# Moving the forget-gate cumulative sum out of the recurrence stream, moving the bonus weight tile earlier, and refining the build-time cost estimate for Vector work

A Trainium2 kernel in Tile, reviewed for correctness before it was run.

## The reference

~~~python
import jax, jax.numpy as jnp
from jax import lax
import numpy as np
D_MODEL = 1024
BATCH = 1
SEQ = 512
DEPTH = 1
CHUNK = 64
N_META = 16
HEAD_DIM = 64
D_RW = D_MODEL // 2
H_RW = D_RW // HEAD_DIM
D_FX = D_MODEL // 2
H_FX = D_FX // HEAD_DIM
LORA_W = 64
LORA_A = 64
LORA_G = 128
D_FF = 4 * D_MODEL
QBLK = 128
C_RW = 3 * D_RW + LORA_W + LORA_A + LORA_G
C_FX = 3 * D_FX + H_FX
C_GATE = 2 * D_MODEL
C_IN = C_RW + C_FX + C_GATE
NORM_EPS = 1e-6
GN_EPS = 64e-5
DECAY_OFFSET = 0.5
kernel_name = "rwkv7_fox_gated_hybrid_trunk"
def rmsnorm(x, g):
    xf = x.astype(jnp.float32)
    y = xf * lax.rsqrt(jnp.mean(xf * xf, axis=-1, keepdims=True) + NORM_EPS)
    return (y * g.astype(jnp.float32)).astype(x.dtype)
def token_shift(f):
    return jnp.pad(f, ((0, 0), (1, 0), (0, 0)))[:, :-1]
def wkv7_scan(r, w, k, v, a, b):
    Bn, Ln, Hn, Nn = r.shape
    s0 = jnp.zeros((Bn, Hn, Nn, Nn), jnp.float32)
    xs = tuple(jnp.moveaxis(t, 1, 0) for t in (r, w, k, v, a, b))
    def step(S, inp):
        rt, wt, kt, vt, at, bt = inp
        sa = jnp.einsum('bhij,bhj->bhi', S, at)
        S = S * wt[:, :, None, :] + sa[..., None] * bt[:, :, None, :] + vt[..., None] * kt[:, :, None, :]
        yt = jnp.einsum('bhij,bhj->bhi', S, rt)
        return S, yt
    _, y = lax.scan(step, s0, xs)
    return jnp.moveaxis(y, 0, 1)
def rwkv7_branch(feat, mu, w0, w_lora_up, a0, a_lora_up, g_lora_up, k_k, k_a, r_k, lnx_g, lnx_b):
    Bn, Ln, _ = feat.shape
    f = feat.astype(jnp.float32)
    f = f + mu * (token_shift(f) - f)
    r, k, v, wd, ad, gd = jnp.split(
        f, [D_RW, 2 * D_RW, 3 * D_RW, 3 * D_RW + LORA_W, 3 * D_RW + LORA_W + LORA_A], axis=-1)
    w_log = -jax.nn.softplus(-(w0 + jnp.tanh(wd) @ w_lora_up)) - DECAY_OFFSET
    decay = jnp.exp(-jnp.exp(w_log))
    a = jax.nn.sigmoid(a0 + ad @ a_lora_up)
    g = jax.nn.sigmoid(gd) @ g_lora_up
    hv = lambda t: t.reshape(Bn, Ln, H_RW, HEAD_DIM)
    kk = hv(k * k_k)
    kk = kk / jnp.maximum(jnp.sqrt(jnp.sum(kk * kk, axis=-1, keepdims=True)), 1e-12)
    k = k * (1.0 + (a - 1.0) * k_a)
    a_h = hv(a)
    y = wkv7_scan(hv(r), hv(decay), hv(k), hv(v), -kk, kk * a_h)
    mean = jnp.mean(y, axis=-1, keepdims=True)
    var = jnp.mean(jnp.square(y - mean), axis=-1, keepdims=True)
    y = (y - mean) * lax.rsqrt(var + GN_EPS)
    y = y.reshape(Bn, Ln, D_RW) * lnx_g + lnx_b
    bonus = jnp.sum(hv(r) * hv(k) * r_k, axis=-1, keepdims=True) * hv(v)
    return (y + bonus.reshape(Bn, Ln, D_RW)) * g
def head_rmsnorm(t, g):
    tf = t.astype(jnp.float32)
    return tf * lax.rsqrt(jnp.mean(tf * tf, axis=-1, keepdims=True) + NORM_EPS) * g
def fox_branch(feat, b_f, q_gain, k_gain):
    Bn, Ln, _ = feat.shape
    q, k, v, fl = jnp.split(feat, [D_FX, 2 * D_FX, 3 * D_FX], axis=-1)
    q = head_rmsnorm(q.reshape(Bn, Ln, H_FX, HEAD_DIM), q_gain)
    k = head_rmsnorm(k.reshape(Bn, Ln, H_FX, HEAD_DIM), k_gain)
    v = v.reshape(Bn, Ln, H_FX, HEAD_DIM)
    log_f = jax.nn.log_sigmoid(fl.astype(jnp.float32) + b_f)
    Lp = -(-Ln // QBLK) * QBLK
    pad = Lp - Ln
    q = jnp.pad(q, ((0, 0), (0, pad), (0, 0), (0, 0)))
    k = jnp.pad(k, ((0, 0), (0, pad), (0, 0), (0, 0)))
    v = jnp.pad(v, ((0, 0), (0, pad), (0, 0), (0, 0)))
    F = jnp.cumsum(jnp.pad(log_f, ((0, 0), (0, pad), (0, 0))), axis=1)
    F = jnp.transpose(F, (0, 2, 1))
    kpos = jnp.arange(Lp)
    scale = HEAD_DIM ** -0.5
    def block(i):
        start = i * QBLK
        qb = lax.dynamic_slice_in_dim(q, start, QBLK, axis=1)
        Fq = lax.dynamic_slice_in_dim(F, start, QBLK, axis=2)
        logits = jnp.einsum('bqhd,bkhd->bhqk', qb, k).astype(jnp.float32) * scale
        logits = logits + (Fq[..., None] - F[:, :, None, :])
        qpos = start + jnp.arange(QBLK)
        mask = kpos[None, :] <= qpos[:, None]
        p = jax.nn.softmax(jnp.where(mask, logits, -jnp.inf), axis=-1)
        return jnp.einsum('bhqk,bkhd->bqhd', p.astype(v.dtype), v)
    out = lax.map(block, jnp.arange(Lp // QBLK))
    out = jnp.moveaxis(out, 0, 1).reshape(Bn, Lp, D_FX)
    return out[:, :Ln]
def setup_inputs(seed: int = 0) -> dict:
    key = jax.random.key(seed)
    ks = jax.random.split(key, 26)
    nrm = lambda k, shape, s: jax.random.normal(k, shape, jnp.float32) * s
    L = DEPTH
    return {
        "x": nrm(ks[0], (BATCH, SEQ, D_MODEL), 1.0),
        "meta": nrm(ks[1], (N_META, D_MODEL), 1.0),
        "norm_mix": 1.0 + nrm(ks[2], (L, D_MODEL), 0.02),
        "w_in": nrm(ks[3], (L, D_MODEL, C_IN), D_MODEL ** -0.5),
        "b_gate": nrm(ks[4], (L, C_GATE), 0.1),
        "b_f": 1.0 + nrm(ks[5], (L, H_FX), 0.5),
        "tm_mu": jax.random.uniform(ks[6], (L, C_RW), jnp.float32),
        "w0": jax.random.uniform(ks[7], (L, D_RW), jnp.float32, -4.0, 1.0),
        "w_lora_up": nrm(ks[8], (L, LORA_W, D_RW), LORA_W ** -0.5),
        "a0": nrm(ks[9], (L, D_RW), 0.1),
        "a_lora_up": nrm(ks[10], (L, LORA_A, D_RW), LORA_A ** -0.5),
        "g_lora_up": nrm(ks[11], (L, LORA_G, D_RW), LORA_G ** -0.5),
        "k_k": 0.85 + nrm(ks[12], (L, D_RW), 0.05),
        "k_a": 1.0 + nrm(ks[13], (L, D_RW), 0.05),
        "r_k": nrm(ks[14], (L, H_RW, HEAD_DIM), 0.1),
        "lnx_g": 1.0 + nrm(ks[15], (L, D_RW), 0.02),
        "lnx_b": nrm(ks[16], (L, D_RW), 0.02),
        "q_gain": 1.0 + nrm(ks[17], (L, HEAD_DIM), 0.02),
        "k_gain": 1.0 + nrm(ks[18], (L, HEAD_DIM), 0.02),
        "w_out_rw": nrm(ks[19], (L, D_RW, D_MODEL), D_RW ** -0.5),
        "w_out_fx": nrm(ks[20], (L, D_FX, D_MODEL), D_FX ** -0.5),
        "w_o": nrm(ks[21], (L, D_MODEL, D_MODEL), D_MODEL ** -0.5),
        "norm_mlp": 1.0 + nrm(ks[22], (L, D_MODEL), 0.02),
        "w_up": nrm(ks[23], (L, D_MODEL, D_FF), D_MODEL ** -0.5),
        "w_down": nrm(ks[24], (L, D_FF, D_MODEL), D_FF ** -0.5),
    }
def reference(x, meta, norm_mix, w_in, b_gate, b_f, tm_mu, w0, w_lora_up, a0, a_lora_up,
              g_lora_up, k_k, k_a, r_k, lnx_g, lnx_b, q_gain, k_gain, w_out_rw, w_out_fx,
              w_o, norm_mlp, w_up, w_down):
    Bn = x.shape[0]
    meta_b = jnp.broadcast_to(meta.astype(x.dtype)[None], (Bn, N_META, D_MODEL))
    h = jnp.concatenate([meta_b, x], axis=1)
    for l in range(DEPTH):
        u = rmsnorm(h, norm_mix[l])
        proj = u @ w_in[l]
        feat_rw = proj[..., :C_RW]
        feat_fx = proj[..., C_RW:C_RW + C_FX]
        gates = jax.nn.sigmoid((proj[..., C_RW + C_FX:] + b_gate[l]).astype(jnp.float32))
        y_rw = rwkv7_branch(feat_rw, tm_mu[l], w0[l], w_lora_up[l], a0[l], a_lora_up[l],
                            g_lora_up[l], k_k[l], k_a[l], r_k[l], lnx_g[l], lnx_b[l])
        y_fx = fox_branch(feat_fx, b_f[l], q_gain[l], k_gain[l])
        merged = gates[..., :D_MODEL] * (y_rw @ w_out_rw[l]) + gates[..., D_MODEL:] * (y_fx @ w_out_fx[l])
        h = h + (merged @ w_o[l]).astype(h.dtype)
        z = rmsnorm(h, norm_mlp[l])
        h = h + (jnp.square(jax.nn.relu(z @ w_up[l])) @ w_down[l]).astype(h.dtype)
    return h[:, N_META:]
_drawn_inputs = setup_inputs
def setup_inputs(seed=0):
    import zlib
    import numpy as np
    out = dict(_drawn_inputs(seed))
    spreads = {}
    factors = {'norm_mix': 3.954,
     'b_gate': 3.612,
     'a0': 4.921,
     'k_k': 64.0,
     'k_a': 3.592,
     'lnx_g': 186.686,
     'lnx_b': 196.254,
     'q_gain': 38.164,
     'k_gain': 38.022,
     'norm_mlp': 12.945}
    for name, (base, spread) in spreads.items():
        noise = np.random.default_rng([zlib.crc32(name.encode()), seed]).standard_normal(out[name].shape)
        drawn = base * np.exp(spread * noise) if base else spread * noise
        out[name] = __import__('jax').numpy.asarray(drawn.astype(out[name].dtype))
    for name, factor in factors.items():
        out[name] = (out[name] * factor).astype(out[name].dtype)
    return out
~~~

## The kernel before

This version passed the check below.

Parts that the change does not touch are left out, as marked.

~~~python
import bisect
import math
from contextlib import ExitStack, nullcontext
import concourse.bass as bass
import concourse.tile as tile
from concourse import mybir
from concourse._compat import with_exitstack
F32 = mybir.dt.float32
F32R = mybir.dt.float32r
BF16 = mybir.dt.bfloat16
I32 = mybir.dt.int32
AF = mybir.ActivationFunctionType
ALU = mybir.AluOpType
AX = mybir.AxisListType
PSUM = bass.MemoryType.PSUM
DRAM = bass.MemoryType.DRAM
T = 528
NM = 16
S = 512
TP = 576
PADT = TP - T
NCH = 9
HT = T // 2
KB = 8
CDEC = math.exp(-0.5)
SLICES = (4, 4, 4, 4)
FIRST = (0, 4, 8, 12)
SLOTS = ("L0", "L1", "bkT", "Bm")
C_MU = 0
C_W0 = 14
C_A0 = 18
C_KK = 22
C_KA = 26
C_RK = 30
C_LG = 34
C_LB = 38
C_QG = 42
C_KG = 43
C_BG = 44
C_BF = 60
C_GN = 61
C_FL = 69
N_PAR = C_FL + 64
B_LORA = 0
B_GD = 1
B_PAIR = 2
B_GATE = 2 + 24
def bc(ap, dim, n):
    shape = list(ap.shape)
    shape.insert(dim, n)
    return ap.unsqueeze(dim).to_broadcast(shape)
class Clock:
    SLACK = 0.15
    HOP = 0.15
    RATE = {"DVE": (0.18, 1.06e-3), "Activation": (0.25, 0.85e-3), "Pool": (0.30, 2.1e-3)}
    def __init__(self, nc):
# ... lines 57 to 61 left out
        self.spans, self.w, self.r, self.free, self.rings = {}, {}, {}, {}, {}
    def last(self, name):
        return max(self.w.get(name, 0.0), self.r.get(name, 0.0))
    def ring(self, tag, n, bufs):
        ring = self.rings.get(tag, [])
        return max([self.last(ring[j]) for j in range(len(ring) - bufs, len(ring) - bufs + n) if 0 <= j < len(ring)] + [0.0])
    def ready(self, *aps):
        return max([self.w.get(a.tensor.name, 0.0) for a in aps] + [0.0])
    def book(self, eng, at, cost):
        sp = self.spans.setdefault(eng, [])
        for j in range(max(bisect.bisect_left(sp, (at, at)) - 1, 0), len(sp)):
            if sp[j][0] - at >= cost or (self.urgent and sp[j][0] > at):
                break
            at = max(at, sp[j][1])
        bisect.insort(sp, (at, at + cost))
        return at
    def read(self):
        new = self.nc.cur_bb.bb.instructions[self.seen:]
        self.seen += len(new)
        for x in new:
            outs = [o.bass_ap for o in x.outs if hasattr(o, "bass_ap")]
            ins = [o.bass_ap for o in x.ins if hasattr(o, "bass_ap")]
            if not outs:
                continue
            for o in outs:
                t = o.tensor
                if hasattr(t, "cap_key") and t.name not in self.free:
                    ring, n = self.rings.setdefault(str(t.cap_key).rsplit("_", 2)[0], []), t.tag_meta.bufs
                    self.free[t.name] = self.last(ring[-n]) if len(ring) >= n else 0.0
                    ring.append(t.name)
            names = [a.tensor.name for a in ins]
            out = outs[0].tensor.name
            eng = "Pool" if out.startswith("wlo") else str(x.engine).split(".")[-1]
            def cols(a):
                return math.prod(n for _, n in a.ap[1:])
            deps = max([self.w.get(n, 0.0) for n in names] + [self.free.get(out, 0.0)])
            if eng == "PE":
                n = cols(outs[0])
                rows, width = x.tile_size
                if ins[0].dtype == F32R:
                    cost = n / 2400 + 0.013
                else:
# ... lines 104 to 106 left out
                    cost += 0.1
                self.pe = end = max(self.pe, deps) + cost
            else:
                size = max([cols(a) for a in outs + (ins if "Reduce" in str(x.opcode) else [])])
                if eng in self.RATE and "DMA" not in str(x.opcode):
                    fixed, per = self.RATE[eng]
                    end = self.book(eng, max(deps, self.last(out)), fixed + per * size) + fixed + per * size
                else:
                    cost = 0.3 + size * 128 * 4 / 2.0e5
                    end = self.book("DMA", max(deps, self.last(out)), cost) + cost + 2.0
            for o in outs:
                self.w[o.tensor.name] = max(self.w.get(o.tensor.name, 0.0), end + self.HOP)
            for n in names:
                self.r[n] = max(self.r.get(n, 0.0), end + self.HOP)
class Event:
    done = False
class Turns:
    ROOM = {0: 0.0, 1: 0.8, 2: 1.5, 3: 1.5, 4: 2.5, 8: 0.5}
# ... lines 125 to 130 left out
    def run(self):
        ck = self.clock
        while self.streams:
            times = []
            for s in self.streams:
                w = s[3]
                times.append(0.0 if w is None else (0.0 if w.done else math.inf) if isinstance(w, Event) else w())
            at = next((i for i, t in enumerate(times) if t + self.ROOM[self.streams[i][0]] <= ck.pe + ck.SLACK), None)
            if at is None:
                at = min(range(len(times)), key=lambda i: times[i])
                assert times[at] < math.inf, "no stream can go on"
                ck.pe = max(ck.pe, times[at])
# ... lines 143 to 151 left out
def kernel_body(ctx, tc, ht, x, win, par, cst, gain, lora, wout, wo, wup, wdn, out, dbg=None):
    nc = tc.nc
    dbg = dbg or {}
    mm = nc.tensor.matmul
    act = nc.scalar.activation
    V, G, A = nc.vector, nc.gpsimd, nc.scalar
    def dump(name, ap):
        if name in dbg:
            nc.sync.dma_start(dbg[name], ap)
    cp = ctx.enter_context(tc.tile_pool(name="cp", bufs=1))
    wp = ctx.enter_context(tc.tile_pool(name="wp", bufs=2))
    dr = ctx.enter_context(tc.tile_pool(name="dr", bufs=1, space=DRAM))
    cs = cp.tile([128, 544], F32, name="cs")
    pr = cp.tile([128, N_PAR], F32, name="pr")
    ident, ones_blk, tmask, cmask = (cs[:, 128 * i:128 * i + 128] for i in range(4))
    mask16 = cs[:, 512:]
    pr1 = cp.tile([128, 14], F32, name="pr1")
    prh = cp.tile([128, 4, 4], F32, name="prh")
    qg8 = cp.tile([128, 1], F32, name="qg8")
    eps = cp.tile([128, 1], F32, name="eps")
    even = cp.tile([128, 2], F32, name="even")
    smask = cp.tile([128, NCH, 64], BF16, name="smask")
    def rsqrt(x, pool, tag, shape, iters=3):
        y = pool.tile(shape, F32, name=tag + "y", tag=tag + "y")
        w = pool.tile(shape, F32, name=tag + "w", tag=tag + "w")
# ... lines 177 to 187 left out
    def load_h(src, low, tag, bufs):
        raw = wp.tile([128, 512], F32, name=tag + "raw", bufs=bufs[0])
        asked.append(nc.sync.dma_start(raw, src))
        hi = wp.tile([128, 512], F32R, name=tag + "hi", bufs=bufs[1])
        lo = wp.tile([128, 512], F32R, name=tag + "lo", bufs=bufs[2])
# ... lines 193 to 198 left out
    def after(ins, prev):
        tc.add_manual_dep(ins.ins, prev.ins.name, mybir.DependencyInfo(mybir.DependencyClass.NoSync, mybir.DependencyReason.DATA),
                          reason="one accumulation at a time")
    table = {"tanh": [], "pin": None}
    def tanh(*args, **kw):
        x = act(*args, func=AF.Tanh, **kw)
        table["tanh"].append(x)
        return x
    def pinned(prev):
        if table["tanh"] or table["pin"] is None:
            p = nc.scalar.preload_act_table_set("natural_log_exp_and_others")
            after(p, prev)
            for x in table["tanh"]:
                after(p, x)
            table["tanh"], table["pin"] = [], p
        return table["pin"]
    def split(hi, lo, x):
        return A.copy(hi, x), V.tensor_tensor(lo, x, hi.bitcast(F32), ALU.subtract)
    def passes(w, x):
        return ((w[0], x[0]), (w[0], x[1]), (w[1], x[0]))
    yp = ctx.enter_context(tc.tile_pool(name="yp", bufs=1))
    kp = ctx.enter_context(tc.tile_pool(name="kp", bufs=1))
    ps = ctx.enter_context(tc.tile_pool(name="ps", bufs=2, space=PSUM))
    gates_d = [dr.tile([128, S], F32, name=f"gd{i}") for i in range(16)]
    ys = {}
    quarters = [[wdn[i][256 * c:256 * c + 256] for c in range(8)] for i in range(4)]
    with ExitStack() as st:
        up = st.enter_context(tc.tile_pool(name="up", bufs=1))
        def ppj(tag):
            return ps.tile([128, 512], F32, name="pj", tag=tag, bufs=2 if tag == "pj" else 1)
        def psm(name="psm"):
            return ps.tile([128, 512], F32, name=name, tag="sm", bufs=4)
        uhi, ulo = (up.tile([128, KB, TP], F32R, name=name)[:, :, PADT:] for name in ("uhi", "ulo"))
        U = (uhi, ulo)
        SEQ = ((NM, T),)
        rp = st.enter_context(tc.tile_pool(name="rp", bufs=1))
        def tshift(blk, dst, tag="tm"):
            tm = rp.tile([128, 1 + T], F32, name="tm", tag=tag)
            V.memset(tm[:, 0:1], 0.0)
            def evac(po, sl):
                act(tm[:, sl.start + 1:sl.stop + 1], po, AF.Copy, scale=pr[:, C_MU + blk:C_MU + blk + 1])
                return V.scalar_tensor_tensor(dst[:, sl], po, pr1[:, blk:blk + 1], tm[:, sl], ALU.mult, ALU.add)
            return evac
        V.memset(eps, 1e-6)
        tiny = rp.tile([128, 1], F32, name="tiny")
        primed, last = {}, {}
        ck = Clock(nc)
        nc.scalar.preload_act_table_set("natural_log_exp_and_others")
        lhi = up.tile([128, 2, T], F32R, name="lhi")
        llo = up.tile([128, 2, T], F32R, name="llo")
        fF = kp.tile([8, T], F32, name="fF", tag="Bm", bufs=2)
        fF_d = dr.tile([8, T], F32, name="fF_d")
        f0 = kp.tile([8, T], F32, name="f0", tag="L0", bufs=2)
        f1 = kp.tile([8, T], F32, name="f1", tag="L1", bufs=2)
        lfs = [rp.tile([128, TP], F32, name=f"lf{i}", tag=("okk", "orr")[i]) for i in range(2)]
        lf, gf = (x[:, :T] for x in lfs)
        with tc.tile_pool(name="xp", bufs=2) as xp:
            ones = xp.tile([128, 128], F32, name="ones", bufs=1)
            V.memset(ones, 1.0)
            xt = [yp.tile([128, KB, HT], F32, name=f"xt{t}", tag=("y_rw", "y_fx")[t]) for t in range(2)]
            nc.sync.dma_start(pr, par)
            for c in range(4):
                nc.sync.dma_start(xt[0][:, 2 * c:2 * c + 2, :].rearrange("p a b -> p (a b)"), ht[0, c])
            raws = []
            for blk in (B_LORA, B_GD, B_PAIR + 3):
# ... lines 264 to 266 left out
                for j in range(2):
                    raw = wp.tile([128, 512], F32, name="wraw", bufs=4)
# ... lines 269 to 271 left out
            ohi, olo = ([xp.tile([128, 512], F32R, name=f"{name}{i}", bufs=1) for i in range(4)] for name in ("ohi", "olo"))
            primed[B_PAIR + 3] = [[wp.tile([128, 512], F32R, name=name, bufs=4) for name in ("whi", "wlo")] for j in range(2)]
# ... lines 274 to 276 left out
            wf = xp.tile([128, KB, 32], F32, name="wf", bufs=1)
            pick = xp.tile([128, 8], F32, name="pick", bufs=1)
# ... lines 279 to 281 left out
            part = [xp.tile([128, HT], F32, name=f"part{i}", bufs=1) for i in range(3)]
            rss = [xp.tile([128, HT], F32, name="rs", bufs=2) for t in range(2)]
# ... lines 284 to 286 left out
            def rest(i):
                V.tensor_tensor(olo[i], raws[i], ohi[i].bitcast(F32), ALU.subtract)
            def square(t, c):
                sqs[t, c] = sq = xp.tile([128, 2, HT], F32, name="sq", bufs=4)
                act(sq, xt[t][:, chunks[c], :], AF.Square)
            def group(po, c, k, a, b):
                g = 2 * (c % 2) + k
                mm(po[32 * g:32 * g + 32], a, b, start=c < 2, stop=c > 1)
            def gate(t, c):
                for k in range(2):
                    group(col[t][1], c, k, wf[:, 2 * c + k, :], xt[t][:, 2 * c + k, :])
            def root(t):
                act(rss[t], col[t][0], AF.Ln, bias=eps, scale=1.0 / 1024 / (1, 32)[t])
# ... lines 300 to 313 left out
            ET = mybir.EngineType
# ... lines 315 to 397 left out
        y_rw = yp.tile([128, 4, S], F32, name="y_rw")
        y_fx = yp.tile([128, 4, S], F32, name="y_fx")
# ... lines 400 to 412 left out
        fp = st.enter_context(tc.tile_pool(name="fp", bufs=1))
        Tt = rp.tile([128, NCH, 2, 64], F32, name="Tt")
# ... lines 415 to 434 left out
        def fetch(job):
# ... lines 436 to 438 left out
            for j in range(2):
                raw = wp.tile([128, 512], F32, name="wraw", bufs=4)
# ... lines 441 to 443 left out
        def convert(job, raws):
# ... lines 445 to 447 left out
            for raw in raws:
                hi = wp.tile([128, 512], F32R, name="whi", bufs=4)
                lo = wp.tile([128, 512], F32R, name="wlo", bufs=4)
# ... lines 451 to 454 left out
        def projections(total):
            fetched, done = None, 0
            while done < total:
# ... lines 458 to 462 left out
                while cur is not None:
# ... lines 464 to 469 left out
                    for a0, a1 in parts:
                        po = None
                        n = 0
                        for k in range(KB):
                            if k % 2 == 0 or a1 - a0 > 300:
                                yield lambda f=po is None: max(ck.ready(*w[k // 4]), block_bank()[0] if f else 0.0)
                            if po is None:
# ... lines 477 to 488 left out
        def gate_job(i):
            def begin():
                def evac(po, sl):
                    gt = fp.tile([128, S], F32, name="gt")
                    act(gt, po, AF.Identity, bias=pr[:, C_BG + i:C_BG + i + 1])
                    A.dma_start(gates_d[i], gt)
                return evac
# ... lines 496 to 500 left out
        def two(j, k):
            ys[4 * j + k] = t = kp.tile([128, 2, S], F32R, name="ys", tag=SLOTS[(4 * j + k) // 2], bufs=2)
# ... lines 503 to 508 left out
                yield fox_done[k]
                split(*two(1, k), y_fx[:, k, :])
            yield normalised[1][1]
            for k in range(2, 4):
                split(*two(0, k), y_rw[:, k, :])
        forgot = Event()
        def forget():
            s_ = act(f0, f0, AF.Identity, bias=pr[:8, C_BF:C_BF + 1])
            V.scalar_tensor_tensor(f1, f0, -1.0, f0, ALU.mult, ALU.max)
            pin = pinned(s_)
            after(act(f1, f1, AF.Exp, scale=-1.0), pin)
            after(act(f1, f1, AF.Ln, bias=1.0), pin)
            V.scalar_tensor_tensor(f1, f0, 0.0, f1, ALU.min, ALU.subtract)
            V.memset(f0, 1.0)
            V.tensor_tensor_scan(fF, f0, f1, 0.0, ALU.mult, ALU.subtract)
            nc.sync.dma_start(fF_d, fF)
            forgot.done = True
        class Fox:
            WHOLE = ((0, HT), (HT, T))
            def __init__(self, p):
                self.b0 = B_PAIR + 6 * p
                self.q_done, self.k_done, self.v_done = (Event() for i in range(3))
            def ask_normed(self, i, parts, name, need):
                d = {}
                def begin():
                    c0 = parts[0][0]
                    d["f"] = f = fp.tile([128, T - c0], F32, name=name, bufs=2)
                    d["sq"] = sq = fp.tile([128, T], F32, name="fsq", tag="fsq", bufs=2)
                    def evac(po, sl):
                        d["s"] = act(sq[:, sl], po, AF.Square)
                        A.copy(f[:, sl.start - c0:sl.stop - c0], po)
                    return evac
                d["in"] = ask(2, self.b0 + i, begin, parts, need)
                return d
            def ask(self, need_q=None, need_k=None):
                self.dq = self.ask_normed(0, SEQ, "qa", need_q)
                self.dk = self.ask_normed(1, self.WHOLE, "ka", need_k)
            def ask_values(self):
                def begin():
                    self.v = fp.tile([128, T], F32, name="vf", tag="fsq", bufs=2)
                    return lambda po, sl: A.copy(self.v[:, sl], po)
                self.v_in = ask(2, self.b0 + 2, begin, need=self.q_done)
            def normed(self, d, parts, gcol):
                yield d["in"]
                f, sq = d["f"], d["sq"]
                yield lambda: max(ck.ready(sq), banks(len(parts)))
                pin = None
                for a0, a1 in parts:
                    pq = psm("pssq")[:, :a1 - a0]
                    mm(pq, ones_blk, sq[:, a0:a1], start=True, stop=True)
                    pin = pin or pinned(d["s"])
                    after(act(sq[:, a0:a1], pq, AF.Ln, bias=eps, scale=1.0 / 64), pin)
                c0 = parts[0][0]
                act(sq[:, c0:], sq[:, c0:], AF.Exp, scale=-0.5)
                V.scalar_tensor_tensor(f, f, gcol, sq[:, c0:], ALU.mult, ALU.mult)
                return f
        def fox_features():
            fox = [Fox(p) for p in range(4)]
            fox[0].ask()
            fox[0].ask_values()
            fox[1].ask(fox[0].k_done, fox[0].v_done)
            for p, x in enumerate(fox):
# ... lines 571 to 573 left out
                if p > 0:
                    x.ask_values()
                q = yield from x.normed(x.dq, SEQ, qg8)
                x.q_done.done = True
                k = yield from x.normed(x.dk, x.WHOLE, pr[:, C_KG:C_KG + 1])
                x.k_done.done = True
                yield x.v_in
                yield lambda: max(ck.ready(x.v), banks(2))
                vt = fp.tile([128, 4, 128], F32, name="vt", bufs=2)
                vm = fp.tile([48, 128], F32, name="vm", bufs=2)
                pv = psm("pv")
                for j in range(4):
                    nc.tensor.transpose(pv[:, 128 * j:128 * j + 128], x.v[:, NM + 128 * j:NM + 128 * j + 128], ident)
                A.copy(vt.rearrange("p a b -> p (a b)"), pv)
                pvm = psm("pvm")
                nc.tensor.transpose(pvm[:16, :128], x.v[:, :NM], ident)
                for e, hs in enumerate(hss):
                    A.copy(vm[32 * e:32 * e + 16, hs], pvm[:16, hs])
                x.v_done.done = True
# ... lines 593 to 595 left out
        def attention():
            pms = [fp.tile([128, 48], F32, name=f"pm{i}") for i in range(2)]
            for pm in pms:
                G.memset(pm, 0.0)
            for p in range(4):
# ... lines 601 to 603 left out
                pT = [fp.tile([128, 10, 128], F32, name=f"pT{e}") for e in range(2)]
                pTm = fp.tile([48, S], F32, name="pTm")
                for e in range(2):
                    nF = fp.tile([128, T], F32, name=f"nF{e}")
                    nc.sync.dma_start(nF, fF_d[2 * p + e:2 * p + e + 1, :].to_broadcast([128, T]))
                    along.append(nF)
                def scored(i):
# ... lines 611 to 614 left out
                    for a, b in parts:
                        for e, hs in enumerate(hss):
                            sc = psm("psc")[:, :b - a]
                            mm(sc, q[hs, 128 * i:128 * i + 128], k[hs, a:b], start=True, stop=True)
                            scs[e].append((sc, a, b))
                    pes, sums = [], []
                    for e in range(2):
                        pe = fp.tile([128, T if i % 2 else T - 128], F32, name=f"pe{i % 2}", bufs=2)
                        nm = fp.tile([128, 2], F32, name="nm", bufs=3)
                        least = 3e38
                        for x, (sc, a, b) in enumerate(scs[e]):
                            if b == n:
                                V.tensor_tensor(sc[:, b - a - 128:], sc[:, b - a - 128:], cmask, ALU.add)
                            V.tensor_tensor_reduce(pe[:, a:b], sc, along[e][:, a:b], -1.0, least, ALU.add, ALU.min, nm[:, x:x + 1])
                            least = nm[:, x:x + 1]
                        rsum = fp.tile([128, 1], F32, name="rsum", bufs=3)
# ... lines 631 to 690 left out
        def fetch_lora():
            if lora_line:
                p, part = lora_line.pop(0)
                raw = rp.tile([128, 128], F32, name="lraw", bufs=2)
# ... lines 695 to 698 left out
        def load_lora(p, part, bufs):
            raw = lora_raws.pop((p, part))
            lw = [wp.tile([128, 128], F32R, name=f"lw{part}{i}", bufs=bufs) for i in range(2)]
# ... lines 702 to 706 left out
        class Pair:
            def __init__(self, p):
                self.p, self.b0 = p, B_PAIR + 6 * p + 3
            def col(self, base):
                return pr[:, base + self.p:base + self.p + 1]
            def ask_block(self, name, i, bufs=1, need=None):
                def begin():
                    t = rp.tile([128, TP], F32, name=name, bufs=bufs)
# ... lines 715 to 722 left out
            def decay(self):
                p = self.p
                lw = load_lora(p, 0, 1)
                self.sg = sg = rp.tile([128, TP], F32, name="sg")
                self.tha = rp.tile([128, TP], F32, name="tha")
                dst = [pad(sg), pad(self.tha)]
                for a0, a1 in ((0, HT), (HT, T)):
                    yield lambda: max(ck.ready(lhi, llo, *lw), banks(2))
                    pos = [psm("pup")[:, :HT] for i in range(2)]
                    for n, (wi, xi) in enumerate(((0, 0), (0, 1), (1, 0))):
                        for po, hs in zip(pos, hss):
                            mm(po, lw[wi][hs], (lhi, llo)[xi][hs, 0, a0:a1], start=n == 0, stop=n == 2)
                    for i in range(2):
                        tanh(dst[i][:, a0:a1], pos[i], bias=prh[:, i, p:p + 1], scale=0.5)
                V.tensor_scalar(dst[0], dst[0], 0.5, 0.5, ALU.mult, ALU.add)
                self.lc = lc = rp.tile([128, TP], F32, name="lc")
                V.tensor_tensor_scan(lc, smask.rearrange("p a b -> p (a b)"), sg, 0.0, ALU.mult, ALU.add)
                self.P = P = rp.tile([128, NCH, 64], F32, name="P")
                act(P.rearrange("p a b -> p (a b)"), lc, AF.Exp, scale=-CDEC)
                act(lc, lc, AF.Exp, scale=CDEC)
                self.pend = rp.tile([128, NCH], F32, name="pend", bufs=4)
                V.tensor_copy(self.pend, P[:, :, 63])
            def keys(self):
                p = self.p
                okr, thr, kp, pinv = self.okk[:, PADT:], self.tha[:, PADT:], self.sg, v9(self.lc)
                self.sq = sq = rp.tile([128, TP], F32, name="sq")
                s_ = act(sq[:, :T], okr, AF.Square, scale=self.col(C_KK))
                yield lambda: max(ck.ready(sq), banks(2))
                for hc in (slice(0, HT), slice(HT, T)):
                    pq = psm("pkk")[:, :HT]
                    mm(pq, ones_blk, sq[:, hc], start=True, stop=True)
                    V.tensor_scalar(sq[:, hc], pq, 1e-24, None, ALU.max)
                pin = pinned(s_)
                after(act(sq[:, :T], sq[:, :T], AF.Ln), pin)
                act(sq[:, :T], sq[:, :T], AF.Exp, scale=-0.5)
                V.tensor_scalar(kp[:, PADT:], thr, prh[:, 2, p:p + 1], prh[:, 3, p:p + 1], ALU.mult, ALU.add)
                V.tensor_tensor(kp[:, PADT:], kp[:, PADT:], okr, ALU.mult)
                V.scalar_tensor_tensor(okr, okr, self.col(C_KK), sq[:, :T], ALU.mult, ALU.mult)
                kkn, kp3, tha3 = v9(self.okk), v9(kp), v9(self.tha)
                self.BK = BK = rp.tile([128, NCH, 2, 64], F32, name="BK", tag="BK")
                self.KT = KT = rp.tile([128, NCH, 2, 64], F32, name="KT", tag="KT")
# ... lines 764 to 767 left out
            def rows(self):
                kkn, r3, P = v9(self.okk), v9(self.orr), self.P
                self.L = l0, l1 = [kp.tile([128, NCH, 128], F32, name=f"L{e}", bufs=2) for e in range(2)]
                V.scalar_tensor_tensor(l0[:, :, 1:64], kkn[:, :, 1:64], -1.0, P[:, :, 0:63], ALU.mult, ALU.mult)
                V.tensor_scalar(l0[:, :, 0:1], kkn[:, :, 0:1], -1.0, None, ALU.mult)
                A.copy(l1[hss[1], :, :64], l0[hss[1], :, :64])
                V.tensor_tensor(l0[:, :, 64:128], r3, P, ALU.mult)
                A.copy(l1[hss[1], :, 64:], l0[hss[1], :, 64:])
                G.tensor_tensor(self.sq[:, :S], self.orr[:, 64:], self.sg[:, 64:], ALU.mult)
            def bonus(self):
                rkb = rp.tile([128, 128], F32, name="rkb", tag="yT")
                after(V.tensor_scalar(rkb, ones_blk, self.col(C_RK), None, ALU.mult), last["DVE"])
                yield lambda: max(ck.ready(rkb, self.sq), banks(1))
                bp = psm("pbn")
                mm(bp, rkb, self.sq[:, :S], start=True, stop=True)
                self.bv = bv = rp.tile([128, S], F32, name="bv", bufs=2)
                V.tensor_tensor(bv, bp, self.ov[:, 64:], ALU.mult)
                act(bv, bv, AF.Identity, bias=self.col(C_LB))
            def scores(self):
                BK, L, KT = self.BK, self.L, self.KT
                self.bkT = bkT = kp.tile([128, NCH, 128], F32, name="bkT", bufs=2)
                self.Bm = Bm = kp.tile([128, NCH, 128], F32, name="Bm", bufs=2)
                for c0 in range(0, NCH, 3):
                    yield lambda: max(ck.ready(BK, *L) if c0 == 0 else 0.0, banks(2))
                    sb, sk = [psm("psr").rearrange("p (a b) -> p a b", b=128) for e in range(2)]
                    for j in range(3):
                        for sp, row, turn in ((sb, 0, 1), (sk, 1, -1)):
                            for (e, hs), os in zip(enumerate(hss), hss[::turn]):
                                mm(sp[os, j, :], BK[hs, c0 + j, row, :], L[e][hs, c0 + j, :], start=True, stop=True)
                    V.tensor_tensor(Bm[:, c0:c0 + 3, :], sb[:, :3, :], bc(tmask, 1, 3), ALU.mult)
                    for e, os in enumerate(hss[::-1]):
                        V.tensor_tensor(L[e][os, c0:c0 + 3, :], sk[os, :3, :], bc(tmask[os], 1, 3), ALU.mult)
                    yield lambda: max(ck.ready(KT), banks(1))
                    pb = psm("pbt").rearrange("p (a b) -> p a b", b=128)
                    for c in range(c0, c0 + 3):
                        nc.tensor.transpose(pb[:, c - c0, :], KT[:, c, :, :].rearrange("p a b -> p (a b)"), ident)
                    A.copy(bkT[:, c0:c0 + 3, :64], pb[:, :3, :64])
                    for hs, os in zip(hss, hss[::-1]):
                        A.copy(bkT[hs, c0:c0 + 3, 64:], pb[os, :3, 64:])
        def inverse(g, Bms, late):
            n2 = 2 * NCH
            Ain = rp.tile([128, 32, 32], F32, name="Ain", tag="Ain")
            G.memset(Ain[:, :, n2:], 0.0)
            AX_ = [rp.tile([128, 1152], F32, name=f"AX{i}", tag=("BK", "KT")[i]) for i in range(2)]
# ... lines 812 to 823 left out
            tmp = rp.tile([128, 256], F32, name="tmp", tag="yT")
# ... lines 825 to 829 left out
            TT = rp.tile([128, 32, 32], F32, name="TT", tag="Ain")
# ... lines 831 to 836 left out
            LIVE = NCH - 1
# ... lines 838 to 864 left out
            W = rp.tile([128, 2 * LIVE, 32], F32, name="W", tag="orr")
# ... lines 866 to 881 left out
        def chain(g, prs):
# ... lines 883 to 885 left out
            def turned(c):
# ... lines 887 to 894 left out
                for hv in hss[:n // 64]:
                    if made[0] % 3 < 2:
                        uv = rp.tile([128, 2, 2, 2, 64], F32, name="uv", bufs=2)
# ... lines 898 to 914 left out
            py = ps.tile([128, 512], F32, name="py", tag="py", bufs=1)
# ... lines 916 to 918 left out
            for c in range(NCH):
                yield lambda: max(ck.ready(uv), ck.ring("ch", 1, 1) if c == 0 else 0.0)
                ch = ps.tile([128, 512], F32, name="pch", tag="ch", bufs=1)[:, :384].rearrange("p (a b c) -> p a b c", b=2, c=64)
# ... lines 922 to 924 left out
                Rs = rp.tile([128, 2, 64], F32, name="Rs")
# ... lines 926 to 934 left out
                if c < NCH - 1:
# ... lines 936 to 941 left out
                    SP = rp.tile([128, 2, 64], F32, name="SP")
# ... lines 943 to 963 left out
        def group_norm(g, y, c0, prs, lws):
            st1 = rp.tile([128, 2, 4], F32, name="st1")
# ... lines 966 to 968 left out
            ysq = rp.tile([128, 2, 4, 64], F32, name="ysq", tag="Ain")
            act(ysq, y, AF.Square)
            st2 = rp.tile([128, 2, 4], F32, name="st2")
            V.tensor_reduce(st2, ysq, AX.X, ALU.add)
            V.tensor_scalar(st2, st2, 1.0 / 64, 64e-5, ALU.mult, ALU.add)
            rs = rsqrt(st2, rp, "rsg", [128, 2, 4])
            yn = ysq.rearrange("p a i d -> p (a i d)").rearrange("p (i a d) -> p i a d", i=4, a=2)
            V.tensor_tensor(yn.rearrange("p i a d -> p a i d"), y, bc(rs, 3, 64), ALU.mult)
# ... lines 977 to 981 left out
            for pr_ in range(2):
                for n, (a, b) in enumerate(passes(lws[pr_], [x[:, 1, NM + 64 * c0:NM + 64 * c0 + 256] for x in (lhi, llo)])):
                    mm(pos[:, pr_, :], a, b, start=n == 0, stop=n == 2)
            for pr_ in range(2):
                p = 2 * g + pr_
                yT = rp.tile([128, 4, 64], F32, name="yT", bufs=1)
                for e, hs in enumerate(hss):
                    A.copy(yT[hs], pt[hss[pr_], :, hs])
                yf = yT.rearrange("p a b -> p (a b)")
                V.scalar_tensor_tensor(yf, yf, pr[:, C_LG + p:C_LG + p + 1], prs[pr_].bv[:, 64 * c0:64 * c0 + 256], ALU.mult, ALU.add)
                V.tensor_tensor(y_rw[:, p, 64 * c0:64 * c0 + 256], yf, pos[:, pr_, :], ALU.mult)
            normalised[g][c0 // 4].done = True
        inverted = [Event() for g in range(2)]
        values_read = [Event() for g in range(2)]
        seconds = []
        chained = [Event() for g in range(2)]
        def recurrent():
# ... lines 999 to 1002 left out
            for g in range(2):
                prs = pairs[2 * g:2 * g + 2]
                for j, q in enumerate(prs):
# ... lines 1006 to 1011 left out
                    yield q.r_in
                    if j == 0 and g > 0:
                        yield chained[0]
                    q.rows()
                    done.done = True
                    yield from q.scores()
                    if g == 0 and j == 0:
                        forget()
                    if j == 0:
                        yield from prs[1].decay()
                    if j == 0 and g > 0:
                        yield values_read[0]
                    yield q.v_in
                    if j == 0 and g > 0:
                        yield normalised[0][1]
                    yield from q.bonus()
                yield from inverse(g, [q.Bm for q in prs], (lambda: pairs[2].ask_keys(inverted[0])) if g == 0 else lambda: None)
                inverted[g].done = True
                turns.add(0, chain(g, prs))
# ... lines 1031 to 1045 left out
    hp = ctx.enter_context(tc.tile_pool(name="hp", bufs=1))
    hres = hp.tile([128, 4, 1024], F32, name="hres")
    wide = [0]
    def ppo():
        return ps.tile([128, 512], F32, name="po", tag="sm", bufs=4)
    def ppd():
        tag = ("pj", "pj", "ch", "py")[wide[0] % 4]
        wide[0] += 1
        return ps.tile([128, 512], F32, name="pd", tag=tag, bufs=2 if tag == "pj" else 1)
    with ExitStack() as st:
        mp = st.enter_context(tc.tile_pool(name="mp", bufs=1))
        ahead = [load_w(wout[0])]
        mhi = mp.tile([128, KB, S], F32R, name="mhi")
        mlo = mp.tile([128, KB, S], F32R, name="mlo")
        table["pin"] = None
        for m in range(KB):
            w = ahead.pop() if ahead else load_w(wout[m])
            pp = []
            for br in range(2):
                g = mp.tile([128, S], F32, name=f"gl{br}", bufs=2)
# ... lines 1066 to 1078 left out
        M = (mhi, mlo)
        wohi = mp.tile([128, KB, 512], F32R, name="wohi")
        wolo = mp.tile([128, KB, 512], F32R, name="wolo")
        gB = mp.tile([128, 1024], F32, name="gB2")
# ... lines 1083 to 1085 left out
        raws = [hp.tile([128, KB, S], F32, name=name + "raw", tag=name) for name in ("zhi", "zlo")]
        pin = pinned(merged)
        early = []
        for j in range(2):
            we = yp.tile([128, 2, 2, 512], F32R, name=f"we{j}", tag=("y_rw", "y_fx")[j])
# ... lines 1091 to 1107 left out
        zhi = hp.tile([128, KB, S], F32R, name="zhi", tag="zhi")
        zlo = hp.tile([128, KB, S], F32R, name="zlo", tag="zlo")
        ssb = mp.tile([128, 4], F32, name="ssb")
        for i in range(4):
            hr = hres[:, i, :512]
            V.tensor_tensor(hr, hr, pd[i], ALU.add)
            xt = mp.tile([128, 1024], F32, name="xt2", bufs=2)
# ... lines 1115 to 1126 left out
        for i in range(4):
# ... lines 1128 to 1135 left out
            xt = mp.tile([128, 1024], F32, name="xt2", bufs=2)
            ss = mp.tile([128, 1], F32, name="ss2", bufs=2)
# ... lines 1138 to 1149 left out
    Z = (zhi, zlo)
    with ExitStack() as st:
        dp = st.enter_context(tc.tile_pool(name="dp", bufs=1))
# ... lines 1153 to 1158 left out
        def up_evac(po, out, by_act):
            r = dp.tile([128, 512], F32, name="r", bufs=2)
# ... lines 1161 to 1178 left out
        FACTORS = (A11, B11), (A12, B21), (A22, T4), (S2, T2), (S3, T3), (S1, T1), (S4, B22)
        AHEAD = 2
# ... lines 1181 to 1183 left out
        def quarter(right, pair, pool=dp, name="traw", bufs=3, queue=nc.sync):
            raw = pool.tile([128, 512], F32, name=name, bufs=bufs)
# ... lines 1186 to 1189 left out
        def factor_sums(p0, j):
# ... lines 1191 to 1193 left out
            pieces = [kp.tile([128, 2, 512], F32, name=f"t{j}", tag=SLOTS[j], bufs=2) for _ in range(2)]
# ... lines 1195 to 1200 left out
        def fill(n):
            while line and len(ready) < n:
                right, p, j = line.pop(0)
                raw = right_factor(right, p + j)
                hi = wp.tile([128, 512], F32R, name="whi", bufs=4)
                lo = wp.tile([128, 512], F32R, name="wlo", bufs=4)
# ... lines 1207 to 1209 left out
        v1, v5 = (dp.tile([128, 2, 512], F32, name=name) for name in ("v1", "v5"))
        x6, x7 = ([ppd() for i in range(2)] for _ in range(2))
        WHOLE, HALVES = slice(0, 512), (slice(0, 256), slice(256, 512))
# ... lines 1213 to 1217 left out
        for p0, n_pairs in zip(FIRST, SLICES):
            fhi = dp.tile([128, max(SLICES), 7, 256], F32R, name="fhi")
            flo = dp.tile([128, max(SLICES), 7, 256], F32R, name="flo")
# ... lines 1221 to 1227 left out
            for n, b_ in enumerate(blocks):
# ... lines 1229 to 1237 left out
                if n % 2 == 0:
                    R = yp.tile([128, 8, 256], F32, name="R", tag=("y_rw", "y_fx")[n // 2 % 2])
# ... lines 1240 to 1244 left out
            first, last = p0 == 0, p0 + n_pairs == 16
            def product(x, left, start, stop, end=False):
                for j in range(n_pairs):
                    fill(1)
# ... lines 1249 to 1258 left out
                    for i, k, u in order:
                        rows, cols = parts(x)[i]
                        for n, (a, c) in enumerate(passes((fhi, flo), u)):
                            mm(x[i][:, cols], a[:, k, left, 128 * rows:128 * rows + 128], c[:, cols], start=start and k == 0 and n == 0,
                               stop=stop and k == n_pairs - 1 and n == 2)
            def own(left, end=False):
                x = [ppo() for i in range(2 + end)]
                product(x, left, True, True, end)
# ... lines 1267 to 1276 left out
            def store(a, b, i, cols=WHOLE, queue=nc.sync):
                r0 = 256 * a + 128 * i
                queue.dma_start(out[r0:r0 + 128, 512 * b:512 * b + 512][:, cols], hr[a][b][:, i, cols])
            def added(a, b, left, op, end=False):
                xs = own(left, end)
                for n, (x, (i, cols)) in enumerate(zip(xs, parts(xs))):
# ... lines 1283 to 1360 left out
def kernel(**inputs):
# ... lines 1362 to 1367 left out
    for name, a in packed.items():
        a = np.ascontiguousarray(a)
        arrays[f"in_{name}"] = a
        args.append(nc.dram_tensor(f"in_{name}", a.shape, mybir.dt.from_np(a.dtype), kind="ExternalInput").ap())
    out = nc.dram_tensor("out_0", (S, 1024), F32, kind="ExternalOutput").ap()
# ... lines 1373 to 1377 left out
~~~

## The change

The forget-gate work leaves the recurrence path. Only the biased copy of the logits stays after the first pair's scores, which frees the `L0` slot. The softplus and the running sum move into the attention feature stream, after the first key block is normalised, and use scratch that borrows the slots of `nF0`, `nF1` and `pT0`. The bonus weight `rkb` gets its own slot and is built in `rows`, so its matmul no longer waits on the `yT` slot. The clock that interleaves the streams now charges Vector scans and wide-stride outputs double.

~~~diff
--- before.py
+++ after.py
@@ -109,8 +109,10 @@
             else:
                 size = max([cols(a) for a in outs + (ins if "Reduce" in str(x.opcode) else [])])
                 if eng in self.RATE and "DMA" not in str(x.opcode):
                     fixed, per = self.RATE[eng]
+                    if eng == "DVE" and (getattr(x, "is_tensor_tensor_scan", False) or any(a.ap[-1][0] > 4 for a in outs + (ins[:1] if "Transpose" in str(x.opcode) else []))):
+                        per *= 2
                     end = self.book(eng, max(deps, self.last(out)), fixed + per * size) + fixed + per * size
                 else:
                     cost = 0.3 + size * 128 * 4 / 2.0e5
                     end = self.book("DMA", max(deps, self.last(out)), cost) + cost + 2.0
@@ -245,12 +247,10 @@
         ck = Clock(nc)
         nc.scalar.preload_act_table_set("natural_log_exp_and_others")
         lhi = up.tile([128, 2, T], F32R, name="lhi")
         llo = up.tile([128, 2, T], F32R, name="llo")
-        fF = kp.tile([8, T], F32, name="fF", tag="Bm", bufs=2)
         fF_d = dr.tile([8, T], F32, name="fF_d")
         f0 = kp.tile([8, T], F32, name="f0", tag="L0", bufs=2)
-        f1 = kp.tile([8, T], F32, name="f1", tag="L1", bufs=2)
         lfs = [rp.tile([128, TP], F32, name=f"lf{i}", tag=("okk", "orr")[i]) for i in range(2)]
         lf, gf = (x[:, :T] for x in lfs)
         with tc.tile_pool(name="xp", bufs=2) as xp:
             ones = xp.tile([128, 128], F32, name="ones", bufs=1)
@@ -511,17 +511,20 @@
             yield normalised[1][1]
             for k in range(2, 4):
                 split(*two(0, k), y_rw[:, k, :])
         forgot = Event()
-        def forget():
-            s_ = act(f0, f0, AF.Identity, bias=pr[:8, C_BF:C_BF + 1])
-            V.scalar_tensor_tensor(f1, f0, -1.0, f0, ALU.mult, ALU.max)
-            pin = pinned(s_)
-            after(act(f1, f1, AF.Exp, scale=-1.0), pin)
-            after(act(f1, f1, AF.Ln, bias=1.0), pin)
-            V.scalar_tensor_tensor(f1, f0, 0.0, f1, ALU.min, ALU.subtract)
-            V.memset(f0, 1.0)
-            V.tensor_tensor_scan(fF, f0, f1, 0.0, ALU.mult, ALU.subtract)
+        forgets = [fp.tile([8, T], F32, name=f"forget{i}", tag=tag) for i, tag in enumerate(("nF0", "nF1", "pT0"))]
+        def biased():
+            return act(forgets[0], f0, AF.Identity, bias=pr[:8, C_BF:C_BF + 1])
+        def forget(prev):
+            fa, fb, fF = forgets
+            V.scalar_tensor_tensor(fb, fa, -1.0, fa, ALU.mult, ALU.max)
+            pin = pinned(prev)
+            after(act(fb, fb, AF.Exp, scale=-1.0), pin)
+            after(act(fb, fb, AF.Ln, bias=1.0), pin)
+            V.scalar_tensor_tensor(fb, fa, 0.0, fb, ALU.min, ALU.subtract)
+            G.memset(fa, 1.0)
+            V.tensor_tensor_scan(fF, fa, fb, 0.0, ALU.mult, ALU.subtract)
             nc.sync.dma_start(fF_d, fF)
             forgot.done = True
         class Fox:
             WHOLE = ((0, HT), (HT, T))
@@ -558,9 +561,9 @@
                     mm(pq, ones_blk, sq[:, a0:a1], start=True, stop=True)
                     pin = pin or pinned(d["s"])
                     after(act(sq[:, a0:a1], pq, AF.Ln, bias=eps, scale=1.0 / 64), pin)
                 c0 = parts[0][0]
-                act(sq[:, c0:], sq[:, c0:], AF.Exp, scale=-0.5)
+                d["s"] = act(sq[:, c0:], sq[:, c0:], AF.Exp, scale=-0.5)
                 V.scalar_tensor_tensor(f, f, gcol, sq[:, c0:], ALU.mult, ALU.mult)
                 return f
         def fox_features():
             fox = [Fox(p) for p in range(4)]
@@ -576,8 +579,10 @@
                 q = yield from x.normed(x.dq, SEQ, qg8)
                 x.q_done.done = True
                 k = yield from x.normed(x.dk, x.WHOLE, pr[:, C_KG:C_KG + 1])
                 x.k_done.done = True
+                if p == 0:
+                    forget(x.dk["s"])
                 yield x.v_in
                 yield lambda: max(ck.ready(x.v), banks(2))
                 vt = fp.tile([128, 4, 128], F32, name="vt", bufs=2)
                 vm = fp.tile([48, 128], F32, name="vm", bufs=2)
@@ -773,11 +778,12 @@
                 A.copy(l1[hss[1], :, :64], l0[hss[1], :, :64])
                 V.tensor_tensor(l0[:, :, 64:128], r3, P, ALU.mult)
                 A.copy(l1[hss[1], :, 64:], l0[hss[1], :, 64:])
                 G.tensor_tensor(self.sq[:, :S], self.orr[:, 64:], self.sg[:, 64:], ALU.mult)
+                self.rkb = rp.tile([128, 128], F32, name="rkb")
+                after(V.tensor_scalar(self.rkb, ones_blk, self.col(C_RK), None, ALU.mult), last["DVE"])
             def bonus(self):
-                rkb = rp.tile([128, 128], F32, name="rkb", tag="yT")
-                after(V.tensor_scalar(rkb, ones_blk, self.col(C_RK), None, ALU.mult), last["DVE"])
+                rkb = self.rkb
                 yield lambda: max(ck.ready(rkb, self.sq), banks(1))
                 bp = psm("pbn")
                 mm(bp, rkb, self.sq[:, :S], start=True, stop=True)
                 self.bv = bv = rp.tile([128, S], F32, name="bv", bufs=2)
@@ -1015,9 +1021,9 @@
                     q.rows()
                     done.done = True
                     yield from q.scores()
                     if g == 0 and j == 0:
-                        forget()
+                        biased()
                     if j == 0:
                         yield from prs[1].decay()
                     if j == 0 and g > 0:
                         yield values_read[0]
~~~

## The check

The check is the build for the chip, then a run in the instruction-level simulator with its race detector on. The run must end, and the outputs must be finite and agree with the reference within bounds. The ways it can end:

A. it passes
B. a data race: two accesses to the same memory (SBUF, PSUM or DRAM) that nothing orders, a PSUM bank conflict among them
C. a semaphore race: a wait that different increments can meet, or an increment or clear that is not ordered with a wait and can change what the wait sees
D. deadlock or hang: instructions wait on each other for ever, whether the build finds the cycle, the simulator stops, or the run times out
E. NaN or inf turns up in an output or on the way
F. wrong values: finite, but they differ from the reference by more than the check allows
G. a read of memory that was never written or still holds another tile's data, or an access out of bounds
H. the build refuses the kernel: no space, an operand or instruction that the hardware rules do not allow, or a check of the builder such as low-precision accumulation
I. the chip stops the program with an error

## The review, before the run

**Order of `biased` and `forget` (least trusted).**
- `biased()` writes `forgets[0]` in the recurrence stream after `q.scores()` for g=0, j=0. `forget(x.dk["s"])` reads it in `fox_features` after the p=0 key norm.
- No Event joins the two; only the `Turns` interleaving decides. If `forget` were traced first, `V.scalar_tensor_tensor(fb, fa, ...)` would read a tile that was never written.
- The fox blocks are asked at level 2, and `fox[0].k` needs two projections of about 5.3 µs each (24 passes of up to 528 columns). Two `ones_blk` norms follow.
- Pair 0's keys block is primed in the head, so its scores should come first. The split itself points the same way: `biased` is useful only if `forget` comes late. The queueing code is not shown, so this is not proved.

**Slots in `fp`.**
- The three scratch tiles are [8, T], 2112 bytes. The `nF` tiles are 2112 bytes and `pT0` is 5120, so no tag grows, and all have bufs=1.
- Attention's `nF0`, `nF1` and `pT0` are first written after `forgot` and the pair-0 features, hence after `forget` in trace order.
- `fa` and `fb` end at the scan. `fF` ends at `nc.sync.dma_start(fF_d, fF)`. The `nF` loads read `fF_d`, which Tile tracks. No slot wait forms a cycle.
- Stale bytes: `nF` is filled whole by its DMA. `pT0` already followed earlier `pT0` tiles for p≥1 and passed, so it reads only what it writes.

**Slots in `kp`.**
- `L0` is now written by f0, pair 0, pair 1. f0's last reader is `biased()`, traced before pair 1's `rows()`.
- `L1` and `Bm` lose a tenant each, which only relaxes them. Pair 2 still waits on `chained[0]`.

**`rkb`.**
- It has bufs=1, is written in `rows` and read in the same pair's `bonus`. The next `rows` is later in the same generator. The write covers all [128, 128].
- `last["DVE"]` is now read earlier. Its assignment is not shown, but nothing visible between `rows` and `bonus` sets it. `last` is created beside `primed` before the head phase.
- `yT` keeps `tmp` and the group-norm tile, and group norm writes both halves of `yT`.

**Space.**
- The one addition is 512 bytes per partition in `rp`.
- Summing the visible tiles before the change gives about 27.6 K (wp), 4.1 K (cp), 16.9 K (yp), 36.9 K (kp), 45.3 K (up), 50.2 K (rp) and 44.2 K (fp), about 225.2 KB.
- The Trainium skill's SBUF page gives 224 KiB (229,376 bytes) active, less descriptor scratch. The earlier version passed at this size, so the usable limit here lies above 208 KiB. About 4 KB seems left, less any hidden buffer counts. It probably fits, but not provably.

**Engine and table order.**
- `G.memset(fa, 1.0)` is on Pool, after a Vector read and before a Vector scan. Tile emits both waits. The operand is SBUF, so Pool may write it.
- `d["s"]` now ends as the Exp on the same engine. `pinned(d["s"])` inside `normed` uses the old value before it is replaced. All manual edges point backwards in trace order.
- The Identity copy needs no special table: the Trainium skill's ScalarE page says cheap functions are in every set.

**Numerics.** |f|, exp(−|f|), ln(1+·), min(f,0)−·, then state·1−log_f: the same formulas in the same precision. `fF` is still minus the cumulative sum.

**Streams.** `forgot` is set before pair 0's features finish. Nothing `fox_features` needs for p=0 waits on `forgot`, so "no stream can go on" gains no cycle.

**Clock.** `a.ap[-1][0]` indexes the same pairs that `cols` unpacks, and the attribute test has a default. It changes the emission order; Tile derives dependencies and semaphores from whatever order results.

Chances: A 0.76, B 0.02, C 0.01, D 0.04, E 0.01, F 0.02, G 0.05, H 0.08, I 0.01.

Forecast: A

## The result

The version passed the check. It also gave the right result on a Trainium2 chip.

## An earlier try

An earlier version of this change deadlocked:

~~~text
DeadlockException: Deadlock detected!
Tile ov_3088 (needed by I-3089, InstMemset from kernel.py::691) is waiting for a slot of tag 'ov' (without tag= or offset=, a tile's tag is its name) of pool 'rp' (bufs=2); all of that tag's slots are held by ov_1060, ov_657.
Tile okk_2182 (needed by I-2183, InstMemset from kernel.py::691) is waiting for a slot of tag 'okk' (without tag= or offset=, a tile's tag is its name) of pool 'rp' (bufs=1); all of that tag's slots are held by okk_862.
Tile lw00_3166 (needed by I-3168, InstTensorCopy from kernel.py::706) is waiting for a slot of tag 'lw00' (without tag= or offset=, a tile's tag is its name) of pool 'wp' (bufs=1); all of that tag's slots are held by lw00_1885.
Tile lraw_3170 (needed by I-3171, InstDMACopy from kernel.py::699) is waiting for a slot of tag 'lraw' (without tag= or offset=, a tile's tag is its name) of pool 'rp' (bufs=2); all of that tag's slots are held by lraw_1899, lraw_1905.
Tile rkb_2892 (needed by I-2893, InstTensorScalarPtr from kernel.py::782) is waiting for a slot of tag 'rkb' (without tag= or offset=, a tile's tag is its name) of pool 'rp' (bufs=1); all of that tag's slots are held by rkb_1072.
[cut]
~~~

From that version to this one:

~~~diff
--- before.py
+++ after.py
@@ -242,22 +242,20 @@
                 return V.scalar_tensor_tensor(dst[:, sl], po, pr1[:, blk:blk + 1], tm[:, sl], ALU.mult, ALU.add)
             return evac
         V.memset(eps, 1e-6)
         tiny = rp.tile([128, 1], F32, name="tiny")
         primed, last = {}, {}
         ck = Clock(nc)
         nc.scalar.preload_act_table_set("natural_log_exp_and_others")
         lhi = up.tile([128, 2, T], F32R, name="lhi")
         llo = up.tile([128, 2, T], F32R, name="llo")
-        fF = kp.tile([8, T], F32, name="fF", tag="Bm", bufs=2)
         fF_d = dr.tile([8, T], F32, name="fF_d")
         f0 = kp.tile([8, T], F32, name="f0", tag="L0", bufs=2)
-        f1 = kp.tile([8, T], F32, name="f1", tag="L1", bufs=2)
         lfs = [rp.tile([128, TP], F32, name=f"lf{i}", tag=("okk", "orr")[i]) for i in range(2)]
         lf, gf = (x[:, :T] for x in lfs)
         with tc.tile_pool(name="xp", bufs=2) as xp:
             ones = xp.tile([128, 128], F32, name="ones", bufs=1)
             V.memset(ones, 1.0)
             xt = [yp.tile([128, KB, HT], F32, name=f"xt{t}", tag=("y_rw", "y_fx")[t]) for t in range(2)]
             nc.sync.dma_start(pr, par)
             for c in range(4):
                 nc.sync.dma_start(xt[0][:, 2 * c:2 * c + 2, :].rearrange("p a b -> p (a b)"), ht[0, c])
@@ -508,27 +506,30 @@
             for k in range(2):
                 split(*two(0, k), y_rw[:, k, :])
             for k in range(3):
                 yield fox_done[k]
                 split(*two(1, k), y_fx[:, k, :])
             yield normalised[1][1]
             for k in range(2, 4):
                 split(*two(0, k), y_rw[:, k, :])
         forgot = Event()
-        def forget():
-            s_ = act(f0, f0, AF.Identity, bias=pr[:8, C_BF:C_BF + 1])
-            V.scalar_tensor_tensor(f1, f0, -1.0, f0, ALU.mult, ALU.max)
-            pin = pinned(s_)
-            after(act(f1, f1, AF.Exp, scale=-1.0), pin)
-            after(act(f1, f1, AF.Ln, bias=1.0), pin)
-            V.scalar_tensor_tensor(f1, f0, 0.0, f1, ALU.min, ALU.subtract)
-            G.memset(f0, 1.0)
-            V.tensor_tensor_scan(fF, f0, f1, 0.0, ALU.mult, ALU.subtract)
+        forgets = [fp.tile([8, T], F32, name=f"forget{i}", tag=tag) for i, tag in enumerate(("nF0", "nF1", "pT0"))]
+        def biased():
+            return act(forgets[0], f0, AF.Identity, bias=pr[:8, C_BF:C_BF + 1])
+        def forget(prev):
+            fa, fb, fF = forgets
+            V.scalar_tensor_tensor(fb, fa, -1.0, fa, ALU.mult, ALU.max)
+            pin = pinned(prev)
+            after(act(fb, fb, AF.Exp, scale=-1.0), pin)
+            after(act(fb, fb, AF.Ln, bias=1.0), pin)
+            V.scalar_tensor_tensor(fb, fa, 0.0, fb, ALU.min, ALU.subtract)
+            G.memset(fa, 1.0)
+            V.tensor_tensor_scan(fF, fa, fb, 0.0, ALU.mult, ALU.subtract)
             nc.sync.dma_start(fF_d, fF)
             forgot.done = True
         class Fox:
             WHOLE = ((0, HT), (HT, T))
             def __init__(self, p):
                 self.b0 = B_PAIR + 6 * p
                 self.q_done, self.k_done, self.v_done = (Event() for i in range(3))
             def ask_normed(self, i, parts, name, need):
                 d = {}
@@ -555,38 +556,38 @@
                 f, sq = d["f"], d["sq"]
                 yield lambda: max(ck.ready(sq), banks(len(parts)))
                 pin = None
                 for a0, a1 in parts:
                     pq = psm("pssq")[:, :a1 - a0]
                     mm(pq, ones_blk, sq[:, a0:a1], start=True, stop=True)
                     pin = pin or pinned(d["s"])
                     after(act(sq[:, a0:a1], pq, AF.Ln, bias=eps, scale=1.0 / 64), pin)
                 c0 = parts[0][0]
-                act(sq[:, c0:], sq[:, c0:], AF.Exp, scale=-0.5)
+                d["s"] = act(sq[:, c0:], sq[:, c0:], AF.Exp, scale=-0.5)
                 V.scalar_tensor_tensor(f, f, gcol, sq[:, c0:], ALU.mult, ALU.mult)
                 return f
         def fox_features():
             fox = [Fox(p) for p in range(4)]
             fox[0].ask()
             fox[0].ask_values()
             fox[1].ask(fox[0].k_done, fox[0].v_done)
             for p, x in enumerate(fox):
                 if p > 1:
                     yield fox_near[p - 2]
                     x.ask(fox_done[p - 2])
                 if p > 0:
                     x.ask_values()
                 q = yield from x.normed(x.dq, SEQ, qg8)
                 x.q_done.done = True
                 k = yield from x.normed(x.dk, x.WHOLE, pr[:, C_KG:C_KG + 1])
                 x.k_done.done = True
                 if p == 0:
-                    forget()
+                    forget(x.dk["s"])
                 yield x.v_in
                 yield lambda: max(ck.ready(x.v), banks(2))
                 vt = fp.tile([128, 4, 128], F32, name="vt", bufs=2)
                 vm = fp.tile([48, 128], F32, name="vm", bufs=2)
                 pv = psm("pv")
                 for j in range(4):
                     nc.tensor.transpose(pv[:, 128 * j:128 * j + 128], x.v[:, NM + 128 * j:NM + 128 * j + 128], ident)
                 A.copy(vt.rearrange("p a b -> p (a b)"), pv)
                 pvm = psm("pvm")
@@ -1014,18 +1015,20 @@
                     if j == 0:
                         prs[1].ask_keys(done)
                         prs[1].ask_values()
                     yield q.r_in
                     if j == 0 and g > 0:
                         yield chained[0]
                     q.rows()
                     done.done = True
                     yield from q.scores()
+                    if g == 0 and j == 0:
+                        biased()
                     if j == 0:
                         yield from prs[1].decay()
                     if j == 0 and g > 0:
                         yield values_read[0]
                     yield q.v_in
                     if j == 0 and g > 0:
                         yield normalised[0][1]
                     yield from q.bonus()
                 yield from inverse(g, [q.Bm for q in prs], (lambda: pairs[2].ask_keys(inverted[0])) if g == 0 else lambda: None)
~~~

## Which parts matter

Each of these was run through the same check:

- the change without its part at lines 113 to 113 (from `end = self.book(eng, max(deps, self.last(out)), fixed + per * size) + `) of the kernel before: passed the check
- the change without its part at lines 249 to 252 (from `fF = kp.tile([8, T], F32, name="fF", tag="Bm", bufs=2)`) of the kernel before: passed the check

## Why

**What the earlier try decides.** That version ran all of `forget()` in `fox_features`, on `f0` (tag `L0`), `f1` (tag `L1`) and `fF` (tag `Bm`), each with `bufs=2`. The build reported a deadlock. The printed lines name the tags `ov`, `okk`, `lw00`, `lraw` and `rkb`, and then the message is cut. No line for `L0` or `L1` is visible, so the cycle below is read from the code.

The order on `L0` is `f0`, then pair 0's tile, then pair 1's tile. Pair 1's first write, in `rows()`, needs the slot of `f0` back. In that try the last reader of `f0` was the scan inside `forget()`.

Suppose `forget()` is traced after pair 1's `rows()`. The order on `L1` is then pair 0, pair 1, `f1`. The first write of `f1` is therefore behind pair 1's `l1`, which is copied from pair 1's `l0`. That `l0` waits for `f0`, `f0` waits for the work that writes `f1`, and the circle closes. The held `okk` and `rkb` tiles fit a pair stopped inside `rows()`, but they do not prove it.

**Why this version is free of it.** `biased()` copies `f0` into `forgets[0]`. It stands after `yield from q.scores()` for g=0, j=0, in the same generator as pair 1's `rows()` and before it. The last access to `f0` is therefore traced before the first write of pair 1's `L0` tile. In SBUF, the rest of the work holds only the `nF0`, `nF1` and `pT0` slots of pool `fp`, which the recurrence does not use in the code shown.

**The scratch slots.** The three tiles are finished at the scan and at `nc.sync.dma_start(fF_d, fF)`. Attention's `nF` tiles are loaded from `fF_d`, so they depend on that store. Had attention's tiles come first in code order on these tags, the scratch would have queued behind them. Any wait on `forgot` lies in lines left out.

**`biased` before `forget`.** No Event in the code shown joins them; the order in which `Turns` resumes the streams does. Tracing `forget` first would read a tile never written, which the check counts as a fault. The pass shows the right order in this build. The run without the cost change at line 113 also passed, so that change is not needed for it. No other cost table and no other block order was run.

**The unused tiles.** The run that kept `fF` and `f1` declared at lines 249 to 252 passed as well. A tile takes its slot at its first write, and neither tile is written any more. Removing the declarations is tidying; the removal of their writes is what changes the order on `L1` and `Bm`.

**`rkb`.** It is written in `rows` and read in the same pair's `bonus`, and the next `rows` comes later in the same generator. Its own tag costs 512 bytes per partition in `rp`, and the build accepted that. The tag `rkb` already existed in the deadlocked try, where it appears as a waiter, and it is unchanged here. It is therefore more likely caught behind the cycle than its cause.

**Numerics and engines.** The formulas are the earlier ones. `G.memset(fa, 1.0)` follows a Vector read and precedes a Vector scan of the same tile, and Tile derives both waits from those accesses.

**Not settled.** The message, as cut, does not show which tags close the cycle. No run isolates `biased()` from the move to `fp`, nor the `rkb` move.

## On a chip

The result states that this version also gave the right values on a Trainium2 chip, so its correctness there rests on that run. Nothing shown gives a measured time of the kernel, so whether the move shortens the kernel stays open.

## The review in hindsight

The forecast was right. The step that most likely decided it was in the `kp` slots: "f0's last reader is `biased()`, traced before pair 1's `rows()`". The deadlocked try lacked exactly that, and the step can be closed from the visible code, because both calls stand in one generator.

The review also chose a sensible place to trust least. It saw that only the interleaving puts `biased()` before `forget`, and it said that this was not proved. The pass settles it for this build.

One point was passed over lightly. "`L1` and `Bm` lose a tenant each, which only relaxes them" is true, but the likely cycle needs the `L1` order as well as `L0`. Following the old tiles into the new position of `forget` could have shown what the split and the new tags avoid. The statement that attention's tiles are first written after `forgot` leans on lines left out, and it held.

## What to carry to other kernels

When work moves from one interleaved stream to another, list each slot tag it touches and write out the tenants in order of first write. Check that no tile is released only by work queued, through the same or a linked tag, behind a later tenant that needs that tile's slot back. A short copy that ends the old tile early, with scratch in slots that the first stream never uses, can break such a cycle. If only the interleaving orders a write before its read, a pass covers the builds that were run and no others.
